# A change to a kernel

A Trainium2 kernel in raw Bass. Each change is traced through the code before it is run; then its result is given, and at the end why.

## The inputs

From the reference program:

~~~python
D_MODEL = 1024
BATCH = 1
SEQ = 512
DEPTH = 2
N_A_LAYERS = DEPTH // 2
N_B_LAYERS = DEPTH - N_A_LAYERS
SSM_GROUP = 16
SSM_GROUPS = D_MODEL // SSM_GROUP
SSM_STATE = 64
SSM_CHUNK = 128
DT_MIN = 1e-3
DT_MAX = 1e-1
HEAD_DIM = 64
N_HEADS = D_MODEL // HEAD_DIM
N_KV_HEADS = N_HEADS // 4
GQA_GROUP = N_HEADS // N_KV_HEADS
WINDOW = 128
ATTN_BLOCK = 128
ROPE_THETA = 500000.0
ROT_DIM = HEAD_DIM // 4
D_FF = 4 * D_MODEL
PLE_DIM = 256
RMS_EPS = 1e-6
NEG_INF = -1e30
RET_HEADS = 8
RET_DK = 64
RET_DV = 128
RET_CHUNK = 128
CONV_W = 1024
CONV_K = 3
MLA_HEADS = 8
MLA_NOPE = 128
MLA_ROPE = 64
MLA_DV = 128
Q_LORA = 384
KV_LORA = 256
ROPE_BASE = 10000.0
EPS = 1e-6
N_EVEN = (DEPTH + 1) // 2
N_ODD = DEPTH // 2
RET_QK = RET_HEADS * RET_DK
RET_V = RET_HEADS * RET_DV
EVEN_SPLITS = (RET_QK, RET_QK, RET_V, RET_V, CONV_W, CONV_W, CONV_W, CONV_W)
EVEN_IN = sum(EVEN_SPLITS)
EVEN_MIX = RET_V + CONV_W
MLA_QK = MLA_NOPE + MLA_ROPE
MLA_V = MLA_HEADS * MLA_DV
def setup_inputs(seed=0):
    out = dict(first_inputs(seed))
    for name, value in second_inputs(seed + 1).items():
        if name != "x":
            out[name + "_2"] = value
    return out
def setup_inputs(seed=0):
    import zlib
    import numpy as np
    out = dict(_drawn_inputs(seed))
    spreads = {}
    factors = {'norm_mix': 3.442,
     'ssm_lambda_re': 8.0,
     'kv_norm': 5.161,
     'attn_sinks': 3.323,
     'norm_ple': 8.0,
     'post_norm_2': 2.852,
     'even_conv_b_2': 8.0,
     'ret_gn_2': 5.016,
     'q_a_norm_2': 8.0,
     'kv_a_norm_2': 4.708}
    for name, (base, spread) in spreads.items():
        noise = np.random.default_rng([zlib.crc32(name.encode()), seed]).standard_normal(out[name].shape)
        drawn = base * np.exp(spread * noise) if base else spread * noise
        out[name] = __import__('jax').numpy.asarray(drawn.astype(out[name].dtype))
    for name, factor in factors.items():
        out[name] = (out[name] * factor).astype(out[name].dtype)
    return out
~~~

## The kernel

This version passes the check below. Parts that the changes do not touch are left out, as marked.

~~~python
from contextlib import ExitStack
import numpy as np
import concourse.bass as bass
from concourse import mybir
F32 = mybir.dt.float32
FR = mybir.dt.float32r
I32 = mybir.dt.int32
ALU = mybir.AluOpType
ACT = mybir.ActivationFunctionType
AX_X = mybir.AxisListType.X
P = 128
TOK = 512
D = 1024
KT = D // P
FF = 4 * D
CHUNKS = FF // D
# ... lines 17 to 19 left out
GR, GH, NST = 64, 16, 64
ST = P // GH
NC = TOK // ST
LEVELS = 6
assert 2 ** LEVELS == NC
SG = 8
NSL = GR // SG
# ... lines 27 to 30 left out
MH, MN, MR = 8, 128, 64
# ... lines 32 to 59 left out
for _name, _n in [("ident", P), ("perm1", P), ("perm2", P), ("permz", P), ("ones", P),
                  ("eps", 1), ("halfpi", 1), ("sgn", 1), ("nsgn", 1), ("inv", 1), ("gam", 4), ("zeta", RH)]:
# ... lines 62 to 77 left out
class Chain:
    def __init__(self, eng, sem):
        self.eng, self.sem, self.n, self.at = eng, sem, 0, None
    def now(self):
        return self.n if self.at is None else self.n + self.at[0] * self.at[1]
    def link(self, ins):
        ins.then_inc(self.sem, 1)
        self.n += 1
        self.eng.wait_ge(self.sem, self.now())
# ... lines 87 to 91 left out
def program(nc, a):
    with ExitStack() as top:
        def sem(name):
            return top.enter_context(nc.semaphore(name))
        def area(stack, name, shape, dt=F32):
            return stack.enter_context(nc.sbuf_tensor(name, shape, dt))
        ps = top.enter_context(nc.psum_tensor("ps", [P, 8, 512], F32))
        NRM, SX, SY, SZ = 4, 5, 6, 7
        raw = area(top, "raw", [P, RING, D])
        cst = area(top, "cst", [P, NCC])
        gp = area(top, "gp", [P, NGC])
        with ExitStack() as s5:
            Wc = area(s5, "Wc", [P, GR, NC])
            Wsn = area(s5, "Wsn", [P, GR, NC])
            bb = area(s5, "bb", [P, 2, GR * GH])
            E = area(s5, "E", [P, 2, SG, P])
            ET = area(s5, "ET", [P, SG, P])
            vsb = area(s5, "vsb", [P, 512])
            z1 = area(s5, "z1", [P, 512])
            z2 = area(s5, "z2", [P, 512])
            z3 = area(s5, "z3", [P, 512])
# ... lines 113 to 130 stand in the diff
            G = area(s5, "G", [P, 2, SG * P])
            yg = area(s5, "yg", [P, 2, 512])
        main = top.enter_context(ExitStack())
        whi = area(main, "whi", [P, RING, D], FR)
        wlo = area(main, "wlo", [P, RING, D], FR)
        h = area(main, "h", [P, KT, TOK])
        rcos = area(main, "rcos", [P, TOK])
        rsin = area(main, "rsin", [P, TOK])
        ev = area(main, "ev", [P, 2, TOK])
        sg = area(main, "sg", [P, TOK])
        sq = area(main, "sq", [P, TOK])
        acc = area(main, "acc", [P, TOK])
        std = area(main, "std", [P, TOK])
        rstd = area(main, "rstd", [P, TOK])
        cols = area(main, "cols", [P, 64])
        X = {}
        def pair(stack, name, tiles=KT):
            X[name] = (area(stack, name + "h", [P, tiles, TOK], FR), area(stack, name + "l", [P, tiles, TOK], FR))
        pair(main, "A")
        with ExitStack() as st:
# ... lines 151 to 154 left out
            with ExitStack() as st2:
                yfm = area(st2, "yfm", [P, KT, ST, NC])
# ... lines 157 to 165 left out
            with ExitStack() as st2:
                q2 = area(st2, "q2", [P, 4, TOK])
                k2 = area(st2, "k2", [P, 4, TOK])
                v2 = area(st2, "v2", [P, NB, D])
# ... lines 170 to 180 left out
        with ExitStack() as st:
# ... lines 182 to 185 left out
            v3 = area(st, "v3", [P, NB, D])
# ... lines 187 to 193 left out
        ysc = nc.dram_tensor("ysc", [NSL, P, 512], F32, kind="Internal").ap()
        raw_in = [sem(f"raw_in{r}") for r in range(RING)]
        hi_ready = sem("hi_ready")
        lo_ready = sem("lo_ready")
        seg_done = sem("seg_done")
        evac = sem("evac")
        x_hi = sem("x_hi")
        x_lo = sem("x_lo")
        to_act = sem("to_act")
        to_dve = sem("to_dve")
        ssq_ready = sem("ssq_ready")
        sq_used = sem("sq_used")
        nrm_ps = sem("nrm_ps")
        nrm_std = sem("nrm_std")
        acc_add = sem("acc_add")
        rope_ps = sem("rope_ps")
        rope_done = sem("rope_done")
        vt_ps = sem("vt_ps")
        vt_done = sem("vt_done")
        silu_done = sem("silu_done")
        dve_ch, act_ch, pool_ch = sem("dve_ch"), sem("act_ch"), sem("pool_ch")
        in_cst, in_lam, in_bc, in_x, in_d = sem("in_cst"), sem("in_lam"), sem("in_bc"), sem("in_x"), sem("in_d")
        in_h, in_p, in_pos = sem("in_h"), sem("in_p"), sem("in_pos")
        in_y = [sem(f"in_y{sl}") for sl in range(NSL)]
        in_a1, in_rt, in_cm = sem("in_a1"), sem("in_rt"), sem("in_cm")
# ... lines 219 to 229 stand in the diff
            sem(n) for n in ("rk_ps", "rs_ps", "rk_sb", "rs_sb", "rkv_ps", "rpv", "r_ps", "r_out"))
        def C(name):
            return cst[:, CC[name]]
        def gain(name, m):
            return gp[:, GC[name].start + m:GC[name].start + m + 1]
        eps = C("eps")
        U1 = 8 * 2 * 2
        U3 = MH * NB
        MSCALE = float(MN + MR) ** -0.5
        LAT_K = {"qb": 3, "kvb": 2}
        squares = (sq, cy)
        def over(x, axis, n):
            x = x.unsqueeze(axis)
            shape = list(x.shape)
            shape[axis] = n
            return x.to_broadcast(shape)
        def by_group(x):
            return x.rearrange("p (g h) -> p g h", h=GH)
        def matrices(eng, ch, out, tr, pw, pi, first, x, z, gs, op):
            def pws(p):
                return over(p[:, first:first + ST, gs].rearrange("p r g -> p g r"), 3, GH)
            def mat(x):
                return over(x[:, gs, :], 2, ST)
            def cols4(x):
                return x.rearrange("p (g r h) -> p g r h", r=ST, h=GH)
# ... lines 255 to 257 left out
        def output_matrices(eng, ch, sl, scratch):
            gs = slice(sl * SG, (sl + 1) * SG)
            return matrices(eng, ch, G[:, sl % 2, :], scratch, pwr, pwi, 1, by_group(bC[:, 0, :]), by_group(bC[:, 1, :]), gs, ALU.subtract)
        finpre = cols[:, 0:KT]
        acc2 = cu[:, 2:]
        block = top.enter_context(nc.Block())
        @block.sync
        def _(sp):
            sp.dma_start(lam[:, :, :], a["lam"]).then_inc(in_lam, 16)
            sp.dma_start(cst[:, :], a["cst"]).then_inc(in_cst, 16)
            sp.dma_start(gp[:, :], a["gp"]).then_inc(in_cst, 16)
            sp.dma_start(bB[:, :, :], a["bc"][:, 0:2, :]).then_inc(in_bc, 16)
            sp.dma_start(u[:, :, :], a["xch"]).then_inc(in_x, 16)
            sp.dma_start(gch[:, :], a["gch"]).then_inc(in_d, 16)
            sp.dma_start(blk[:, :], a["blk"]).then_inc(in_d, 16)
            sp.dma_start(bC[:, :, :], a["bc"][:, 2:4, :]).then_inc(in_bc, 16)
# ... lines 274 to 283 stand in the diff
            sp.dma_start(rcos[:, :].bitcast(I32), a["pos"].partition_broadcast(P)).then_inc(in_pos, 16)
            def back(sl):
                sp.wait_ge(y_out[sl % 2], 16 * (sl // 2 + 1))
                for g in range(SG):
                    sp.dma_start(yfm[GH * g:GH * (g + 1), sl, :, :],
                                 ysc[sl, :, g * NC:(g + 1) * NC].rearrange("(t h) c -> h t c", h=GH)).then_inc(in_y[sl], 16)
            for sl in range(NSL):
                sp.wait_ge(yg_ready, sl + 1)
                sp.dma_start(ysc[sl, :, :], yg[:, sl % 2, :]).then_inc(y_out[sl % 2], 16)
                if sl:
                    back(sl - 1)
            back(NSL - 1)
            sp.dma_start(rmask[:, :, :], a["rmask"]).then_inc(in_rt, 16)
            sp.dma_start(xi[:, :, :], a["xi"]).then_inc(in_rt, 16)
            with sp.Fori(1, NS // RING) as i:
                for r in range(RING):
                    sp.wait_ge(lo_ready, RING * i + (r - RING + 1))
                    sp.dma_start(raw[:, r, :], a["w"][RING * i + r, :, :]).then_inc(raw_in[r], 16)
            for m in range(KT):
                sp.wait_ge(fin, m + 1)
                sp.dma_start(a["out"][m, :, :], h[:, m, :]).then_inc(out_sem, 16)
            sp.wait_ge(out_sem, 16 * KT)
# ... lines 306 to 316 stand in the diff
                ch.link(nc.gpsimd.memset(Wsn[:, gs, 0:1], 0.0))
                for k in range(LEVELS):
                    m = 2 ** k
                    w_r, w_i = (wt[:, k, q, gs].unsqueeze(2).to_broadcast([P, GR // 2, m]) for q in range(2))
                    s1, s2, s3, s4 = (Tf[:, q * 1024:q * 1024 + GR // 2 * m].rearrange("p (g c) -> p g c", c=m) for q in range(4))
                    nc.gpsimd.tensor_tensor(s1, Wc[:, gs, 0:m], w_r, ALU.mult)
                    nc.gpsimd.tensor_tensor(s2, Wsn[:, gs, 0:m], w_i, ALU.mult)
                    nc.gpsimd.tensor_tensor(s3, Wc[:, gs, 0:m], w_i, ALU.mult)
                    ch.link(nc.gpsimd.tensor_tensor(s4, Wsn[:, gs, 0:m], w_r, ALU.mult))
                    nc.gpsimd.tensor_tensor(Wc[:, gs, m:2 * m], s1, s2, ALU.subtract)
                    last = nc.gpsimd.tensor_tensor(Wsn[:, gs, m:2 * m], s3, s4, ALU.add)
                    if k < LEVELS - 1:
# ... lines 329 to 335 stand in the diff
            with pool.Fori(0, NS // RING) as i:
                for r in range(RING):
                    pool.wait_ge(hi_ready, RING * i + r + 1)
                    nc.gpsimd.tensor_tensor(wlo[:, r, :], raw[:, r, :], whi[:, r, :].bitcast(F32), ALU.subtract).then_inc(lo_ready, 1)
        @block.scalar
        def _(act):
            ch = Chain(act, act_ch)
            got = [0]
            nrm = [0]
            xs = [0]
            act.wait_ge(in_lam, 16)
            nc.scalar.activation(tab[:, 0, :], lam[:, 2, :], ACT.Exp).then_inc(tabs, 1)
            act.wait_ge(ang, 1)
            act.wait_ge(in_cst, 32)
            nc.scalar.activation(tab[:, 5, :], tab[:, 1, :], ACT.Exp)
            nc.scalar.activation(tab[:, 6, :], tab[:, 4, :], ACT.Sin)
            ch.link(nc.scalar.activation(tab[:, 7, :], tab[:, 4, :], ACT.Abs))
            nc.scalar.activation(tab[:, 8, :], tab[:, 7, :], ACT.Sin, bias=C("halfpi"), scale=-1.0).then_inc(tabs, 1)
            act.wait_ge(in_x, 16)
            nc.scalar.activation(S[:, :, :], u[:, :, :], ACT.Square).then_inc(sq_x, 1)
            act.wait_ge(ss_ps, 1)
            nc.scalar.activation(ssum[:, 1, :], ps[:, NRM, 0:NC], ACT.Sqrt, bias=eps, scale=1.0 / D).then_inc(std_x, 1)
            for sl in range(NSL):
                if sl:
                    act.wait_ge(v_ps, sl)
                for half in range(2):
                    act.wait_ge(et_ps, 2 * sl + half + 1)
                    nc.scalar.copy(ET[:, 4 * half:4 * half + 4, :], ps[:, 2 + half, :].rearrange("p (g n) -> p g n", g=4)).then_inc(et_sb, 1)
# ... lines 364 to 396 left out
            act.wait_ge(s_ready, NSL)
            for t in range(LEAD):
                split_strip(t, 0)
            for sl in range(NSL):
                act.wait_ge(y_ps, sl + 1)
                if sl >= 2:
                    act.wait_ge(y_out[sl % 2], 16 * (sl // 2))
                nc.scalar.activation(yg[:, sl % 2, :], ps[:, 2 + sl % 2, :], ACT.Gelu_apprx_tanh).then_inc(yg_ready, 1)
# ... lines 405 to 407 left out
            for m in range(KT):
                act.wait_ge(in_y[m], 16 * SG)
                nc.scalar.activation(X["A"][0][:, m, :].rearrange("p (c t) -> p c t", t=ST),
# ... lines 411 to 427 left out
            def mlp(layer):
                root(D)
# ... lines 430 to 450 left out
            def gate(layer):
                root(D)
# ... lines 453 to 470 left out
            root(D)
# ... lines 472 to 518 left out
            root(D)
            nrm[0] += 1
            asked()
            nc.scalar.activation(std[:, :], sq[:, :], ACT.Sqrt, bias=eps, scale=1.0 / D).then_inc(nrm_std, 1)
# ... lines 523 to 563 left out
            def post(name):
# ... lines 565 to 569 left out
                root(D)
# ... lines 571 to 578 left out
            root(D)
# ... lines 580 to 625 left out
        def _(pe):
            nrm = [0]
            pe.wait_ge(in_d, 48)
            pe.wait_ge(in_cst, 32)
            def second_turn(sl):
                pe.wait_ge(z_ready, sl + 1)
                if sl:
                    pe.wait_ge(s_ready, sl)
                nc.tensor.matmul(ps[:, SZ, :], C("permz"), z2[:, :], start=True, stop=True).then_inc(zp, 1)
            def transpose_inputs(sl):
                pe.wait_ge(e_ready, sl + 1)
                for half in range(2):
                    if sl:
                        pe.wait_ge(et_sb, 2 * sl - 1 + half)
                    for g in range(4):
                        last = nc.tensor.transpose(ps[:, 2 + half, g * P:(g + 1) * P], E[:, sl % 2, 4 * half + g, :], C("ident"))
                    last.then_inc(et_ps, 1)
            pe.wait_ge(ss_x, 1)
            nc.tensor.matmul(ps[:, NRM, 0:NC], blk[:, :], ssum[:, 0, :], start=True, stop=True).then_inc(ss_ps, 1)
            transpose_inputs(0)
            for sl in range(NSL):
                pe.wait_ge(c_ready, 1)
                for g in range(SG):
                    gg = sl * SG + g
                    last = nc.tensor.matmul(ps[:, gg // 32, gg % 32 * GH:(gg % 32 + 1) * GH], E[:, sl % 2, g, :], bC[:, 0, gg * GH:(gg + 1) * GH],
                                            start=True, stop=True)
                last.then_inc(e_used, 1)
                if sl:
                    second_turn(sl - 1)
                pe.wait_ge(et_sb, 2 * sl + 2)
                pe.wait_ge(u_ready, 1)
                if sl:
                    pe.wait_ge(v_sb, sl)
                for g in range(SG):
                    last = nc.tensor.matmul(ps[:, SX, g * NC:(g + 1) * NC], ET[:, g, :], u[:, sl * SG + g, :], start=True, stop=True)
                last.then_inc(v_ps, 1)
                if sl + 1 < NSL:
# ... lines 663 to 671 stand in the diff
                    pe.wait_ge(g_ready, sl - 1)
                pe.wait_ge(s_ready, sl + 1)
                if sl >= 2:
# ... lines 675 to 681 stand in the diff
                last.then_inc(y_ps, 1)
            def product(slot, k, bank, xh, xl, first, last):
                w = slice(k * P, (k + 1) * P)
                out = ps[:, bank, :]
                nc.tensor.matmul(out, whi[:, slot, w], xh, start=first, stop=False)
                nc.tensor.matmul(out, whi[:, slot, w], xl, start=False, stop=False)
                return nc.tensor.matmul(out, wlo[:, slot, w], xh, start=False, stop=last)
            def strip(name, l, j, x, xt, step=1, each=None):
                slot, bank = (S0[name] + j) % RING, (OUT0[name] + j) % RING
                pe.wait_ge(lo_ready, S0[name] + l + 1)
                pe.wait_ge(evac, OUT0[name] + l - RING + 1)
                for k in range(KT):
                    if j == 0:
                        pe.wait_ge(x_lo, xt + step * k + 1)
# ... lines 696 to 949 left out
                pe.wait_ge(p_ready, U1 + un + 1)
                if un >= 2:
                    pe.wait_ge(pt_ready, U1 + un - 1)
                transposes(sm3[:, un % SLOTS, :], 2 + un % 2, un % NB + 1).then_inc(pt_ps, 1)
                if un:
                    values3(un - 1)
            values3(U3 - 1)
            strips("oout", "C", XT["oo"])
            norm()
        @block.vector
        def _(dve):
            ch = Chain(dve, dve_ch)
            V = nc.vector
# ... lines 963 to 970 stand in the diff
            V.tensor_tensor(lr, lre, dt, ALU.mult)
            ch.link(V.tensor_tensor(th, lim, dt, ALU.mult))
            def reduce_angle(x, k):
                ch.link(V.tensor_scalar(k, x, 1.0 / TWO_PI, ROUND, ALU.mult, ALU.add))
                ch.link(V.tensor_scalar(k, k, ROUND, None, ALU.subtract))
                for part in (PI_A, PI_B, PI_C):
                    ch.link(V.scalar_tensor_tensor(x, k, -part, x, ALU.mult, ALU.add))
            reduce_angle(th, y)
            V.tensor_scalar(r, th, -PI_IN, PI_IN, ALU.max, ALU.min).then_inc(ang, 1)
            dve.wait_ge(tabs, 2)
            dve.wait_ge(in_cst, 32)
            V.tensor_tensor(ar, mag, cs, ALU.mult)
            V.tensor_tensor(ai, mag, sn, ALU.mult)
            V.tensor_tensor(t1, lre, lre, ALU.mult)
            ch.link(V.tensor_tensor(t2, lim, lim, ALU.mult))
            V.tensor_tensor(den, t1, t2, ALU.add)
            ch.link(V.tensor_scalar(nr, ar, 1.0, None, ALU.subtract))
            V.reciprocal(inv, den)
            V.tensor_tensor(t1, nr, lre, ALU.mult)
            ch.link(V.tensor_tensor(t2, ai, lim, ALU.mult))
            ch.link(V.tensor_tensor(cr, t1, t2, ALU.add))
            V.tensor_tensor(cr, cr, inv, ALU.mult)
            V.tensor_tensor(t1, ai, lre, ALU.mult)
            ch.link(V.tensor_tensor(t2, nr, lim, ALU.mult))
            ch.link(V.tensor_tensor(ci, t1, t2, ALU.subtract))
            ch.link(V.tensor_tensor(ci, ci, inv, ALU.mult))
            V.tensor_scalar(sci, ci, C("nsgn"), None, ALU.mult)
            V.tensor_scalar(nsci, ci, C("sgn"), None, ALU.mult)
            def cmul(o_r, o_i, a_r, a_i, b_r, b_i, s1, s2):
                V.tensor_tensor(s1, a_r, b_r, ALU.mult)
                ch.link(V.tensor_tensor(s2, a_i, b_i, ALU.mult))
                ch.link(V.tensor_tensor(o_r, s1, s2, ALU.subtract))
# ... lines 1003 to 1010 stand in the diff
            ch.link(V.tensor_copy(pwi[:, 1, :], ai))
            m = 1
            while m < ST:
                ab_r, ab_i = (over(pw[:, m, :], 1, m) for pw in (pwr, pwi))
                s1, s2 = (bt[:, k * 256:k * 256 + GR * m].rearrange("p (r g) -> p r g", r=m) for k in range(2))
                cmul(pwr[:, m + 1:2 * m + 1, :], pwi[:, m + 1:2 * m + 1, :], pwr[:, 1:m + 1, :], pwi[:, 1:m + 1, :], ab_r, ab_i, s1, s2)
                m *= 2
            ch.link(V.tensor_scalar(spi[:, :, :], pwi[:, :, :], C("nsgn"), None, ALU.mult))
# ... lines 1019 to 1048 stand in the diff
            b1, b2 = by_group(bB[:, 0, :]), by_group(bB[:, 1, :])
            bb1, bb2, btg = by_group(bb[:, 0, :]), by_group(bb[:, 1, :]), by_group(bt[:, :])
            for o, x, z, s in ((bb1, b1, b2, sci), (bb2, b2, b1, nsci)):
                V.tensor_tensor(o, x, per_group(cr), ALU.mult)
                ch.link(V.tensor_tensor(btg, z, per_group(s), ALU.mult))
# ... lines 1054 to 1059 stand in the diff
                gs = slice(sl * SG, (sl + 1) * SG)
                dve.wait_ge(v_sb, sl + 1)
                dve.wait_ge(w_ready, 2 * sl // NSL + 1)
                V.tensor_tensor(gc(z1[:, :]), Wc[:, gs, :], gc(vsb[:, :]), ALU.mult)
                V.tensor_copy(dec[:, :, 1:NC], over(m8[:, gs], 2, NC - 1))
                dve.wait_ge(vp, sl + 1)
                ch.link(V.tensor_tensor(gc(z2[:, :]), Wsn[:, gs, :], gc(ps[:, SY, :]), ALU.mult))
                ch.link(V.tensor_tensor(z1[:, :], z1[:, :], z2[:, :], ALU.add))
                V.tensor_tensor_scan(z2[:, :], dec[:, :, :].rearrange("p g c -> p (g c)"), z1[:, :], 0.0, ALU.mult, ALU.add).then_inc(z_ready, 1)
            def turn_back(sl):
                gs = slice(sl * SG, (sl + 1) * SG)
                dve.wait_ge(z_ready, sl + 1)
                V.tensor_tensor(gc(z1[:, :]), Wc[:, gs, :], gc(z2[:, :]), ALU.mult)
                dve.wait_ge(zp, sl + 1)
                ch.link(V.tensor_tensor(gc(z3[:, :]), Wsn[:, gs, :], gc(ps[:, SZ, :]), ALU.mult))
                V.tensor_tensor(S[:, gs, 1:NC], gc(z1[:, :])[:, :, 0:NC - 1], gc(z3[:, :])[:, :, 0:NC - 1], ALU.subtract).then_inc(s_ready, 1)
                dve.wait_ge(s_ready, sl + 1)
            def inputs(sl):
                gs = slice(sl * SG, (sl + 1) * SG)
                if sl:
                    dve.wait_ge(e_ready, sl)
                if sl >= 2:
                    dve.wait_ge(et_ps, 2 * sl - 2)
                    dve.wait_ge(e_used, sl - 1)
                matrices(V, ch, E[:, sl % 2, :, :].rearrange("p g n -> p (g n)"), bt[:, :], pwr, spi, 0, bb1, bb2, gs, ALU.add).then_inc(e_ready, 1)
            def outputs(sl):
                if sl > 2:
# ... lines 1087 to 1104 stand in the diff
                turn_back(sl)
            for sl in range(2, NSL):
                outputs(sl)
            dve.wait_ge(g_ready, NSL - 2)
            def ask(ins):
                ins.then_inc(to_act, 1)
                asks[0] += 1
            def answered():
                given[0] += 1
                dve.wait_ge(to_dve, given[0])
            def out_ready(name, o, ends=1):
                dve.wait_ge(seg_done, SEG0[name] + ends * (o + 1))
            def bank(name, o):
                return ps[:, (OUT0[name] + o) % RING, :]
            def low(dst, m, src, g=None):
# ... lines 1120 to 1122 left out
                if g is None:
                    V.tensor_tensor(lo, src, hi, ALU.subtract).then_inc(x_lo, 1)
                else:
                    V.scalar_tensor_tensor(lo, src, g, hi, ALU.mult, ALU.subtract).then_inc(x_lo, 1)
# ... lines 1127 to 1130 left out
            def add_square(last):
                dve.wait_ge(acc_add, adds[0])
                V.tensor_tensor(acc[:, :], acc[:, :], sq[:, :], ALU.add).then_inc(ssq_ready if last else acc_add, 1)
                adds[0] += not last
            def root(dst=rstd):
                nrm[0] += 1
                dve.wait_ge(nrm_std, nrm[0])
                ch.link(V.reciprocal(dst[:, :], std[:, :]))
# ... lines 1139 to 1141 left out
            def rotate(n, src, dst, part_bank, cos, sin, s1, s2):
                V.tensor_tensor(s1, src, cos, ALU.mult)
                dve.wait_ge(rope_ps, n + 1)
                ch.link(V.tensor_tensor(s2, part_bank, sin, ALU.mult))
                V.tensor_tensor(dst, s1, s2, ALU.add).then_inc(rope_done, 1)
# ... lines 1147 to 1149 left out
            for m in range(KT):
# ... lines 1151 to 1154 left out
                V.tensor_tensor(X["A"][1][:, m, :].rearrange("p (c t) -> p c t", t=ST), yfm[:, m, :, :].rearrange("p t c -> p c t"),
                                X["A"][0][:, m, :].bitcast(F32).rearrange("p (c t) -> p c t", t=ST), ALU.subtract).then_inc(x_lo, 1)
            dve.wait_ge(in_pos, 16)
            ch.link(V.tensor_copy(rsin[:, :], rcos[:, :].bitcast(I32)))
            ch.link(V.tensor_scalar(rsin[:, :], rsin[:, :], C("inv"), None, ALU.mult))
# ... lines 1160 to 1164 left out
            for m in range(KT + 1):
# ... lines 1166 to 1172 left out
                if m < KT:
                    dve.wait_ge(evac, OUT0["glu"] + 2 * m + 2)
                    ask(V.tensor_tensor(h[:, m, :], h[:, m, :], ev[:, 0, :], ALU.add))
                    dve.wait_ge(to_act, asks[0])
            def mlp(layer):
                root()
                for kind, c in (("up", 0), ("up", 1), ("down", 0), ("up", 2), ("down", 1), ("up", 3), ("down", 2), ("down", 3)):
                    name = f"{kind}{layer}_{c}"
                    if kind == "up":
                        x = X["AC"[c % 2]]
                        with dve.Fori(0, 8 // RING) as i:
                            for j in range(RING):
# ... lines 1185 to 1188 left out
                                V.tensor_tensor(x[1][:, o, :], sg[:, :], x[0][:, o, :].bitcast(F32), ALU.subtract).then_inc(x_lo, 1)
                        xs[0] += 8
                    elif c < CHUNKS - 1:
                        with dve.Fori(0, 8 // RING) as i:
                            for j in range(RING):
                                o = RING * i + j
                                dve.wait_ge(seg_done, SEG0[name] + o + 1)
                                V.tensor_tensor(h[:, o, :], bank(name, j), h[:, o, :], ALU.add).then_inc(evac, 1)
                    else:
                        dve.wait_ge(evac, OUT0[name])
                        start_sum()
                        for m in range(KT):
                            out_ready(name, m)
                            V.tensor_tensor(h[:, m, :], bank(name, m), h[:, m, :], ALU.add).then_inc(evac, 1)
# ... lines 1203 to 1205 left out
            def gate(layer):
# ... lines 1207 to 1213 left out
                def finish(m):
# ... lines 1215 to 1219 left out
                    else:
# ... lines 1221 to 1223 left out
                        last = V.tensor_tensor(acc2, acc2, cy[:, :], ALU.add)
# ... lines 1225 to 1228 left out
                for m in range(KT + 1):
# ... lines 1230 to 1233 left out
                    if m < KT:
                        answered()
                        ch.link(V.tensor_tensor(ev[:, 1, :], sg[:, :], ple[:, m, :], ALU.mult))
                        ask(V.tensor_tensor(h[:, m, :], h[:, m, :], ev[:, 1, :], ALU.add))
# ... lines 1238 to 1254 left out
            def masked_max(un):
# ... lines 1256 to 1259 left out
                V.tensor_tensor(sm1[:, un % SLOTS, :, :], ps[:, un % 2, :].rearrange("p (n k) -> p n k", n=2), msk, ALU.add).then_inc(sc_out, 1)
                dve.wait_ge(sc_out, un + 1)
                ch.link(V.tensor_reduce(mx, sm1[:, un % SLOTS, :, :], AX_X, ALU.max))
                ch.link(V.tensor_scalar(mm, mx, float(HD) ** -0.5, gain("sink", un // 4 * 2 + un // 2 % 2), ALU.mult, ALU.max))
                ask(V.tensor_scalar(ng, mm, -1.0, None, ALU.mult))
            def normed(un):
# ... lines 1266 to 1268 left out
                ch.link(V.tensor_tensor(dn, rsum, es, ALU.add))
                ch.link(V.reciprocal(rc_, dn))
# ... lines 1271 to 1295 left out
            for m in range(KT):
                out_ready("wo", m)
                V.tensor_tensor(h[:, m, :], bank("wo", m), h[:, m, :], ALU.add).then_inc(evac, 1)
# ... lines 1299 to 1313 left out
            ch.link(V.reciprocal(sq[:, :], std[:, :]))
# ... lines 1315 to 1341 left out
            def masked_scores(jp, b):
# ... lines 1343 to 1345 left out
                V.tensor_tensor(by_chunk(ev[:, 1, :]), by_chunk(ps[:, (SZ, SY)[b], :]), over(rmask[:, hh, :], 1, NB), ALU.mult).then_inc(rs_sb, 1)
            def decayed(jp):
# ... lines 1348 to 1354 left out
                V.tensor_tensor(by_chunk(q2[:, jp, :]), by_chunk(q2[:, jp, :]), over(xi[:, jp, :], 1, NB), ALU.mult)
                masked_scores(jp, 0)
            def states(jp):
# ... lines 1358 to 1360 left out
                for n in range(2, NB):
                    last = V.scalar_tensor_tensor(acc[:, n * P:(n + 1) * P], acc[:, (n - 1) * P:n * P], gam,
                                                  ps[:, SX, (n - 1) * P:n * P], ALU.mult, ALU.add)
# ... lines 1364 to 1366 left out
            def head_out(jp, b):
# ... lines 1368 to 1370 left out
                ch.link(V.reciprocal(std[:, :], std[:, :]))
                ch.link(V.tensor_tensor(std[:, :], ps[:, (SZ, SY)[b], :], std[:, :], ALU.mult))
                V.scalar_tensor_tensor(sgr[:, hh, :], std[:, :], gain("gn", hh), sgr[:, hh, :], ALU.mult, ALU.mult).then_inc(r_out, 1)
            for k in range(8):
# ... lines 1375 to 1386 left out
                ch.link(V.scalar_tensor_tensor(cy[:, :], cu[:, 1:TOK + 1], gain("cw", 8 + k), cy[:, :], ALU.mult, ALU.add))
                ch.link(V.scalar_tensor_tensor(cy[:, :], cu[:, 2:TOK + 2], gain("cw", 16 + k), cy[:, :], ALU.mult, ALU.add))
# ... lines 1389 to 1403 left out
            def post(name, buf, g, ends):
# ... lines 1405 to 1411 left out
                for m in range(KT + 1):
                    if m < KT:
# ... lines 1414 to 1418 left out
                        last = V.tensor_tensor(h[:, m, :], h[:, m, :], ev[:, m % 2, :], ALU.add)
# ... lines 1420 to 1457 left out
            def masked_max3(un):
                n, q0 = (un % NB + 1) * P, 8 * (un % SLOTS)
                dve.wait_ge(sc_ps, U1 + un + 1)
                V.tensor_tensor(sm3[:, un % SLOTS, 0:n], ps[:, un % 2, 0:n], cm[:, TOK - n:TOK], ALU.add).then_inc(sc_out, 1)
                dve.wait_ge(sc_out, U1 + un + 1)
                ch.link(V.tensor_reduce(cols[:, q0:q0 + 1], sm3[:, un % SLOTS, 0:n], AX_X, ALU.max))
                ask(V.tensor_scalar(cols[:, q0 + 1:q0 + 2], cols[:, q0:q0 + 1], -MSCALE, None, ALU.mult))
            def normed3(un):
                n, q0 = (un % NB + 1) * P, 8 * (un % SLOTS)
                answered()
                ch.link(V.reciprocal(cols[:, q0 + 3:q0 + 4], cols[:, q0 + 2:q0 + 3]))
# ... lines 1469 to 1493 left out
def constants():
    f = np.float32
    cst = np.zeros((P, NCC), f)
    cst[:, CC["ident"]] = np.eye(P)
# ... lines 1498 to 1511 left out
    inv = (f(10000.0) ** (-np.arange(0, MR, 2, dtype=f) / f(MR))).astype(f)
    cst[:, CC["inv"]] = inv[np.arange(P) % 32][:, None]
# ... lines 1514 to 1518 left out
    rel = k[None, :] - k[:, None]
    rmask = np.where(rel[:, None, :] >= 0, np.exp(lg[None, :, None] * np.maximum(rel, 0)[:, None, :]), 0.0) * RDK ** -0.5
    xi = np.stack([np.exp(lg[2 * j + (k >= 64)][:, None] * (k[None, :] + 1.0)) for j in range(4)], 1)
    inv1 = (f(500000.0) ** (-np.arange(0, 16, 2, dtype=f) / f(16))).astype(f)
    ang = (np.arange(TOK, dtype=f)[None, :] * inv1[:, None]).astype(f)
    rope1 = np.zeros((P, 2, TOK), f)
    rope1[:, 0] = 1.0
    for b in (0, 64):
        for q in (0, 8):
            rope1[b + q:b + q + 8, 0], rope1[b + q:b + q + 8, 1] = np.cos(ang), np.sin(ang)
    kj, qi = np.arange(256)[None, :], k[:, None] + P
    band = (kj <= qi) & (qi - kj < WIN)
    gen, first = np.where(band, 0.0, NEG), np.where(band & (kj >= P), 0.0, NEG)
# ... lines 1532 to 1538 stand in the diff
    K, M = w.shape
    per = KT // k_tiles
    b = w.reshape(k_tiles, P, M // P // per, per, P).transpose(2, 1, 3, 0, 4).reshape(M // P // per, P, per * k_tiles * P)
    return b if b.shape[2] == D else np.concatenate([b, np.zeros(b.shape[:2] + (D - b.shape[2],), w.dtype)], 2)
def layouts(v):
    consts, diag = constants()
    heads = [(2 * j + b) * GQA + g for j in range(2) for g in range(GQA) for b in range(2)]
    hc = (np.array(heads)[:, None] * HD + np.arange(HD)[None, :]).ravel()
    w = {"proj0": strips_of(v["w_ple_proj"][0], 2), "proj1": strips_of(v["w_ple_proj"][1], 2)}
    glu = strips_of(v["ssm_w_glu"][0])
    w["glu"] = np.stack([glu[8:], glu[:8]], 1).reshape(16, P, D)
    for i in range(2):
        for c in range(CHUNKS):
            w[f"up{i}_{c}"] = strips_of(v["w_up"][i][:, c * D:(c + 1) * D])
            w[f"down{i}_{c}"] = strips_of(v["w_down"][i][c * D:(c + 1) * D])
# ... lines 1554 to 1558 left out
    w["even"] = np.concatenate([ein[:24], np.stack([ein[32:40], ein[40:48], ein[24:32], ein[48:56]], 1).reshape(32, P, D)])
    eo = v["even_w_out_2"][0]
    w["eout"] = np.stack([strips_of(eo[D:]), strips_of(eo[:D])], 1).reshape(16, P, D)
# ... lines 1562 to 1565 left out
    qb = v["w_qb_2"][0].reshape(QL, MH, MN + MR)
    qb = np.concatenate([qb[:, :, :MN].reshape(QL, -1), qb[:, :, MN:].reshape(QL, -1)], 1)
    w["qb"] = strips_of(qb, 3)
    kvb = v["w_kvb_2"][0].reshape(KL, MH, 2 * P)
    w["kvb"] = strips_of(np.concatenate([kvb[:, :, :P].reshape(KL, -1), kvb[:, :, P:].reshape(KL, -1)], 1), 2)
    w["oout"] = strips_of(v["odd_w_out_2"][0])
    def cols(x):
        return x.reshape(-1, P).T
    g = {"mix1": v["norm_mix"][1], "kvn": v["kv_norm"], "mlp0": v["norm_mlp"][0], "mlp1": v["norm_mlp"][1], "ple0": v["norm_ple"][0],
         "ple1": v["norm_ple"][1], "fin": v["norm_final"], "pre0": v["pre_norm_2"][0], "pre1": v["pre_norm_2"][1],
         "post0": v["post_norm_2"][0], "post1": v["post_norm_2"][1], "gn": v["ret_gn_2"][0], "qa": v["q_a_norm_2"][0],
         "kva": v["kv_a_norm_2"][0], "cw": v["even_conv_w_2"][0].reshape(-1), "cb": v["even_conv_b_2"][0]}
    gpack = np.concatenate([cols(g[n]) if n != "sink" else np.broadcast_to(v["attn_sinks"][0][heads][None, :], (P, 16)) for n in GC], 1)
    x = v["x"][0]
    xt = x.reshape(NC, ST, GR, GH)[:, ::-1]
    dup = lambda z: np.concatenate([z, z], 0)
    lam = np.stack([dup(v["ssm_lambda_re"][0].T), dup(v["ssm_lambda_im"][0].T),
                    np.broadcast_to(v["ssm_log_dt"][0][None, :], (P, GR))], 1)
# ... lines 1584 to 1590 stand in the diff
        "xch": xt.transpose(1, 3, 2, 0).reshape(P, GR, NC),
        "xfm": x.T.reshape(KT, P, TOK).transpose(1, 0, 2),
        "p": v["p"][:, 0].transpose(0, 2, 1).reshape(2, 2, P, TOK).transpose(0, 2, 1, 3),
        "pos": v["positions_2"][0],
    }
def kernel(**inputs):
    import concourse.bacc as bacc
    from concourse.bass_utils import run_bass_kernel_spmd as run
    arrays = {k: np.ascontiguousarray(x) for k, x in layouts({k: np.asarray(x) for k, x in inputs.items()}).items()}
    nc = bacc.Bacc("TRN2", target_bir_lowering=False, num_devices=1)
    a = {k: nc.dram_tensor("in_" + k, x.shape, mybir.dt.from_np(x.dtype), kind="ExternalInput").ap() for k, x in arrays.items()}
    a["out"] = nc.dram_tensor("out", (KT, P, TOK), F32, kind="ExternalOutput").ap()
    program(nc, a)
    arrays = {"in_" + k: x for k, x in arrays.items()}
    got = run(nc, [arrays], core_ids=[0]).results[0]["out"]
    return np.ascontiguousarray(got.reshape(D, TOK).T)[None]
~~~

## The check

Each version is built for the chip and then run in the instruction-level simulator with its race detector on. The run must end, and the outputs must be finite and agree with the reference within bounds. A version can fail by a data race, a semaphore race, a deadlock, NaN or inf, wrong values, a read of memory that it has not written, or a refusal by the build. The simulator fills memory that was never written with NaN and refuses most reads of bytes that still belong to an earlier tile. The race detector takes semaphore waits and drains, with what follows from them, as order. Queue order serves between TensorE's matmuls and transposes, except in the row-tile case below; on another engine it does not order a compute instruction's write after an earlier compute instruction's read, whatever the distance. It also counts as data races, when nothing orders them, two engines on one PSUM bank and 32-partition quadrant, reads included; two matmuls from different row tiles of one tiling mode into one bank and quadrant; and two Pool instructions in which different Q7 cores both read or both write the same 16 partitions, the cores being counted from each operand's start partition. A wait on an engine's compute instruction covers its earlier compute instructions. Most reads of SBUF or PSUM bytes last written under another tensor's name are refused, padding included.

## Change 1, to the kernel above

~~~diff
--- before.py
+++ after.py
@@ -113,18 +113,18 @@
             dec = area(s5, "dec", [P, SG, NC])
             lam = area(s5, "lam", [P, 3, GR])
             wt = area(s5, "wt", [P, LEVELS, 2, GR])
-            T = area(s5, "T", [P, ST * GH, GR])
+            T = area(s5, "T", [P, 2, ST * GH, GR // 2])
             S = area(s5, "S", [P, GR, NC])
             u = area(s5, "u", [P, GR, NC])
             bB = area(s5, "bB", [P, 2, GR * GH])
             d16 = area(s5, "d16", [GH, 2, D])
-            tab = area(s5, "tab", [P, 24, GR])
+            tab = area(s5, "tab", [P, 26, GR])
             bC = area(s5, "bC", [P, 2, GR * GH])
             pwr = area(s5, "pwr", [P, ST + 1, GR])
             pwi = area(s5, "pwi", [P, ST + 1, GR])
             spi = area(s5, "spi", [P, ST + 1, GR])
             bt = area(s5, "bt", [P, W8])
-            kst = area(s5, "kst", [P, GH, GR])
+            kst = area(s5, "kst", [P, 2, GH, GR // 2])
             blk = area(s5, "blk", [P, P])
             gch = area(s5, "gch", [P, GR])
             ssum = area(s5, "ssum", [P, 3, NC])
@@ -219,11 +219,12 @@
         fin, out_sem = sem("fin"), sem("out_sem")
         tabs, ang, sq_x, ss_x, ss_ps, std_x, u_ready = (sem(n) for n in ("tabs", "ang", "sq_x", "ss_x", "ss_ps", "std_x", "u_ready"))
         c_ready = sem("c_ready")
-        u_gain, turns, w_ready = sem("u_gain"), sem("turns"), sem("w_ready")
+        u_gain, w_ready = sem("u_gain"), sem("w_ready")
         e_ready, e_used, et_ps, et_sb, v_ps, v_sb, vp, z_ready, zp, s_ready = (
             sem(n) for n in ("e_ready", "e_used", "et_ps", "et_sb", "v_ps", "v_sb", "vp", "z_ready", "zp", "s_ready"))
         g_first = sem("g_first")
-        kst_ready, t_zero, toep, g_ready, y_ps, yg_ready = (sem(n) for n in ("kst_ready", "t_zero", "toep", "g_ready", "y_ps", "yg_ready"))
+        kst_ready, t_zero, g_ready, y_ps, yg_ready = (sem(n) for n in ("kst_ready", "t_zero", "g_ready", "y_ps", "yg_ready"))
+        toep = [sem("toep0"), sem("toep1")]
         y_out = [sem("y_out0"), sem("y_out1")]
         sc_ps, sc_out, p_ready, pt_ps, pt_ready, o_ps, o_out = (sem(n) for n in ("sc_ps", "sc_out", "p_ready", "pt_ps", "pt_ready", "o_ps", "o_out"))
         rk_ps, rs_ps, rk_sb, rs_sb, rkv_ps, rpv, r_ps, r_out = (
@@ -274,10 +275,11 @@
             sp.dma_start(d16[:, :, :], a["d16"]).then_inc(in_d, 16)
             for r in range(RING):
                 sp.dma_start(raw[:, r, :], a["w"][r, :, :]).then_inc(raw_in[r], 16)
-            sp.wait_ge(kst_ready, 1)
             sp.wait_ge(t_zero, 1)
-            for t in range(ST):
-                sp.dma_start(T[GH * (ST - 1 - t):P, GH * t:GH * (t + 1), :], kst[0:GH * (t + 1), :, :]).then_inc(toep, 16)
+            for half in range(2):
+                sp.wait_ge(kst_ready, half + 1)
+                for t in range(ST):
+                    sp.dma_start(T[GH * (ST - 1 - t):P, half, GH * t:GH * (t + 1), :], kst[0:GH * (t + 1), half, :, :]).then_inc(toep[half], 16)
             sp.wait_ge(s_ready, NSL)
             sp.dma_start(ev[:, :, :], a["p"][0, :, :, :]).then_inc(in_p, 16)
             sp.dma_start(h[:, :, :], a["xfm"]).then_inc(in_h, 16)
@@ -306,11 +308,23 @@
         @block.gpsimd
         def _(pool):
             ch = Chain(pool, pool_ch)
+            pool.wait_ge(tabs, 2)
+            turn_r, turn_i, s1, s2, s3 = (tab[:, k, :] for k in range(21, 26))
+            def square_turn(o_r, o_i, w_r, w_i):
+                nc.gpsimd.tensor_tensor(s1, w_r, w_i, ALU.mult)
+                nc.gpsimd.tensor_tensor(s2, w_r, w_r, ALU.mult)
+                ch.link(nc.gpsimd.tensor_tensor(s3, w_i, w_i, ALU.mult))
+                nc.gpsimd.tensor_tensor(o_r, s2, s3, ALU.subtract)
+                ch.link(nc.gpsimd.tensor_tensor(o_i, s1, s1, ALU.add))
+            square_turn(turn_r, turn_i, tab[:, 8, :], tab[:, 6, :])
+            square_turn(turn_r, turn_i, turn_r, turn_i)
+            square_turn(wt[:, 0, 0, :], wt[:, 0, 1, :], turn_r, turn_i)
+            for k in range(1, LEVELS):
+                square_turn(wt[:, k, 0, :], wt[:, k, 1, :], wt[:, k - 1, 0, :], wt[:, k - 1, 1, :])
             pool.wait_ge(sq_x, 1)
             pool.wait_ge(in_d, 48)
             nc.gpsimd.tensor_tensor(u[:, :, :], u[:, :, :], gch[:, :].unsqueeze(2).to_broadcast([P, GR, NC]), ALU.mult).then_inc(u_gain, 1)
-            pool.wait_ge(turns, 1)
-            Tf = T[:, :, :].rearrange("p m g -> p (m g)")
+            Tf = T[:, :, :, :].rearrange("p b m g -> p (b m g)")
             for half in range(2):
                 gs = slice(half * GR // 2, (half + 1) * GR // 2)
                 nc.gpsimd.memset(Wc[:, gs, 0:1], 1.0)
@@ -329,7 +343,7 @@
                         ch.link(last)
                 last.then_inc(w_ready, 1)
                 pool.wait_ge(w_ready, half + 1)
-            nc.gpsimd.memset(T[:, :, :], 0.0).then_inc(t_zero, 1)
+            nc.gpsimd.memset(T[:, :, :, :], 0.0).then_inc(t_zero, 1)
             pool.wait_ge(c_ready, 1)
             for sl in range(2):
                 output_matrices(nc.gpsimd, ch, sl, bB[:, sl, :]).then_inc(g_first, 1)
@@ -663,9 +677,12 @@
                     transpose_inputs(sl + 1)
                 pe.wait_ge(v_sb, sl + 1)
                 nc.tensor.matmul(ps[:, SY, :], C("permz"), vsb[:, :], start=True, stop=True).then_inc(vp, 1)
-            second_turn(NSL - 1)
-            pe.wait_ge(toep, 16 * ST)
+            pe.wait_ge(et_sb, 2 * NSL)
             for sl in range(NSL):
+                if sl == 2:
+                    second_turn(NSL - 1)
+                if sl % (NSL // 2) == 0:
+                    pe.wait_ge(toep[2 * sl // NSL], 16 * ST)
                 if sl < 2:
                     pe.wait_ge(g_first, sl + 1)
                 else:
@@ -675,7 +692,7 @@
                     pe.wait_ge(yg_ready, sl - 1)
                 for g in range(SG):
                     gg = sl * SG + g
-                    nc.tensor.matmul(ps[:, 2 + sl % 2, g * NC:(g + 1) * NC], T[:, :, gg], u[:, gg, :],
+                    nc.tensor.matmul(ps[:, 2 + sl % 2, g * NC:(g + 1) * NC], T[:, gg // (GR // 2), :, gg % (GR // 2)], u[:, gg, :],
                                      start=True, stop=False)
                     last = nc.tensor.matmul(ps[:, 2 + sl % 2, g * NC:(g + 1) * NC], G[:, sl % 2, g * P:(g + 1) * P], S[:, gg, :],
                                             start=False, stop=True)
@@ -963,8 +980,8 @@
             asks, given, nrm, xs = [0], [0], [0], [0]
             def t(k):
                 return tab[:, k, :]
-            dt, lr, th, y, r, mag, sn, cs, ar, ai, den, inv, nr, cr, ci, sci, nsci, t1, t2, m8, w_r, w_i = (
-                t(k) for k in (0, 1, 2, 3, 4, 5, 6, 8, 9, 10, 11, 12, 13, 14, 15, 16, 17, 18, 19, 20, 21, 22))
+            dt, lr, th, y, r, mag, sn, cs, ar, ai, den, inv, nr, cr, ci, sci, nsci, t1, t2, m8 = (
+                t(k) for k in (0, 1, 2, 3, 4, 5, 6, 8, 9, 10, 11, 12, 13, 14, 15, 16, 17, 18, 19, 20))
             lre, lim = lam[:, 0, :], lam[:, 1, :]
             dve.wait_ge(in_lam, 16)
             dve.wait_ge(tabs, 1)
@@ -1003,8 +1020,6 @@
                 V.tensor_tensor(s1, a_r, b_i, ALU.mult)
                 ch.link(V.tensor_tensor(s2, a_i, b_r, ALU.mult))
                 ch.link(V.tensor_tensor(o_i, s1, s2, ALU.add))
-            dve.wait_ge(sq_x, 1)
-            V.tensor_reduce(ssum[:, 0, :], S[:, :, :].rearrange("p g c -> p c g"), AX_X, ALU.add).then_inc(ss_x, 1)
             V.memset(pwr[:, 0, :], 1.0)
             V.memset(pwi[:, 0, :], 0.0)
             V.tensor_copy(pwr[:, 1, :], ar)
@@ -1019,30 +1034,8 @@
             ch.link(V.tensor_tensor(m8, mag, mag, ALU.mult))
             ch.link(V.tensor_tensor(m8, m8, m8, ALU.mult))
             ch.link(V.tensor_tensor(m8, m8, m8, ALU.mult))
-            V.tensor_copy(w_r, cs)
-            ch.link(V.tensor_copy(w_i, sn))
-            def square_turn(o_r, o_i, w_r, w_i):
-                ch.link(V.tensor_tensor(dt, w_r, w_i, ALU.mult))
-                V.tensor_tensor(t1, w_r, w_r, ALU.mult)
-                ch.link(V.tensor_tensor(t2, w_i, w_i, ALU.mult))
-                V.tensor_tensor(o_r, t1, t2, ALU.subtract)
-                return V.tensor_scalar(o_i, dt, 2.0, None, ALU.mult)
-            def turn_by(k):
-                return wt[:, k, 0, :], wt[:, k, 1, :]
-            ch.link(square_turn(w_r, w_i, w_r, w_i))
-            ch.link(square_turn(w_r, w_i, w_r, w_i))
-            ch.link(square_turn(*turn_by(0), w_r, w_i))
-            for k in range(1, LEVELS):
-                last = square_turn(*turn_by(k), *turn_by(k - 1))
-                if k < LEVELS - 1:
-                    ch.link(last)
-            last.then_inc(turns, 1)
-            dve.wait_ge(ss_x, 1)
-            V.memset(S[:, :, 0:1], 0.0)
-            dve.wait_ge(std_x, 1)
-            ch.link(V.reciprocal(ssum[:, 2, :], ssum[:, 1, :]))
-            dve.wait_ge(u_gain, 1)
-            V.tensor_tensor(u[:, :, :], u[:, :, :], over(ssum[:, 2, :], 1, GR), ALU.mult).then_inc(u_ready, 1)
+            dve.wait_ge(sq_x, 1)
+            V.tensor_reduce(ssum[:, 0, :], S[:, :, :].rearrange("p g c -> p c g"), AX_X, ALU.add).then_inc(ss_x, 1)
             dve.wait_ge(in_bc, 32)
             def per_group(x):
                 return over(x, 2, GH)
@@ -1054,6 +1047,12 @@
                 ch.link(V.tensor_tensor(o, o, btg, ALU.add))
             V.tensor_scalar(bC[:, 0, :], bC[:, 0, :], C("sgn"), None, ALU.mult).then_inc(c_ready, 1)
             V.memset(dec[:, :, 0:1], 0.0)
+            dve.wait_ge(ss_x, 1)
+            V.memset(S[:, :, 0:1], 0.0)
+            dve.wait_ge(std_x, 1)
+            ch.link(V.reciprocal(ssum[:, 2, :], ssum[:, 1, :]))
+            dve.wait_ge(u_gain, 1)
+            V.tensor_tensor(u[:, :, :], u[:, :, :], over(ssum[:, 2, :], 1, GR), ALU.mult).then_inc(u_ready, 1)
             def gc(x):
                 return x.rearrange("p (g c) -> p g c", g=SG)
             def scan(sl):
@@ -1087,18 +1086,16 @@
                     dve.wait_ge(g_ready, sl - 2)
                 dve.wait_ge(y_ps, sl - 1)
                 output_matrices(V, ch, sl, bt[:, :]).then_inc(g_ready, 1)
-            inputs(0)
+            dve.wait_ge(in_d, 48)
+            ch.link(V.tensor_tensor(d16[:, 0, :], d16[:, 0, :], d16[:, 1, :], ALU.mult))
+            skip = d16[:, 0, :].rearrange("p (b h g) -> p b h g", b=2, h=GH)
             inputs(1)
             for sl in range(NSL):
-                if sl == NSL - 1:
-                    dve.wait_ge(e_used, NSL)
-                    dve.wait_ge(e_ready, NSL)
-                    ch.link(V.tensor_tensor(bt[0:GH, :], d16[:, 0, :], d16[:, 1, :], ALU.mult))
-                    for b in range(2):
-                        copied = V.tensor_copy(kst[:, :, 32 * b:32 * b + 32].rearrange("p h g -> p g h"), by_group(ps[:, b, :]))
-                    ch.link(copied)
-                    V.tensor_tensor(kst[0:GH, :, :], kst[0:GH, :, :], bt[0:GH, :].rearrange("p (h g) -> p h g", g=GR), ALU.add).then_inc(kst_ready, 1)
-                    dve.wait_ge(kst_ready, 1)
+                if sl in (NSL // 2, NSL - 1):
+                    b = int(sl == NSL - 1)
+                    dve.wait_ge(e_used, NSL // 2 * (b + 1))
+                    ch.link(V.tensor_copy(kst[:, b, :, :].rearrange("p h g -> p g h"), by_group(ps[:, b, :])))
+                    V.tensor_tensor(kst[0:GH, b, :, :], kst[0:GH, b, :, :], skip[:, b, :, :], ALU.add).then_inc(kst_ready, 1)
                 scan(sl)
                 if sl + 2 < NSL:
                     inputs(sl + 2)
@@ -1532,7 +1529,7 @@
     cm = np.zeros((P, TOK), f)
     cm[:, TOK - P:] = np.where(k[None, :] <= k[:, None], 0.0, NEG)
     blk = (k[:, None] // GH == k[None, :] // GH).astype(f)
-    diag = np.repeat(np.eye(GH, dtype=f), GR, 1)
+    diag = np.tile(np.repeat(np.eye(GH, dtype=f), GR // 2, 1), (1, 2))
     return {"cst": cst, "rmask": rmask.astype(f), "xi": xi.astype(f), "rope1": rope1, "msk1": np.stack([first, gen, gen], 1).astype(f),
             "cm": cm, "blk": blk}, diag
 def strips_of(w, k_tiles=KT):
@@ -1584,7 +1581,7 @@
     br, bi = (v[n][0].transpose(1, 0, 2).reshape(NST, -1) for n in ("ssm_b_re", "ssm_b_im"))
     cr, ci = (v[n][0].transpose(2, 0, 1).reshape(NST, -1) for n in ("ssm_c_re", "ssm_c_im"))
     bcp = np.stack([np.concatenate(z, 0) for z in ((br, bi), (bi, br), (cr, ci), (ci, cr))], 1)
-    d16 = np.stack([np.broadcast_to(v["ssm_d"][0].reshape(GR, GH).T.reshape(1, D), (GH, D)), diag], 1)
+    d16 = np.stack([np.broadcast_to(v["ssm_d"][0].reshape(2, GR // 2, GH).transpose(0, 2, 1).reshape(1, D), (GH, D)), diag], 1)
     return consts | {
         "w": np.concatenate([w[n] for n, _, _ in PHASES]), "gp": gpack, "lam": lam, "bc": bcp, "d16": d16,
         "gch": np.tile(v["norm_mix"][0].reshape(GR, GH).T, (ST, 1)),
~~~

### Trace

1. The diff, in order:
   - `T` becomes `[P, 2, 256/2, 32]`-style (`[P, 2, ST * GH, GR // 2]`), `kst` becomes `[P, 2, GH, GR // 2]`, and `tab` grows from 24 to 26 rows.
   - Semaphore `turns` goes, and `toep` becomes a list of two.
   - SP: the Toeplitz DMAs run in two halves on `kst_ready` 1 and 2.
   - Pool: it computes the turn powers into `tab` rows 21 to 25 and `wt`, waiting on `tabs`. The `T` views and the `T` memset are re-indexed.
   - PE: a wait for `et_sb` 16 comes in, `second_turn(7)` moves to output trip 2, and `toep[0]`/`toep[1]` are awaited at trips 0 and 4. The `T` operand is re-indexed.
   - DVE: the square-turn block goes, the `ssum` reduction moves later, and the scaling of `u` moves after `c_ready`.
   - DVE: the line `inputs(0)` is replaced by the `d16` product. The `kst` copies move to trips 4 and 7.
   - Host: `diag` and `d16` take half-major order.

2. Shapes. ST = 128/16 = 8 and NC = 64, so `T` is [128, 2, 128, 32], the same 8192 elements per partition as before. `kst` stays at 1024 elements. `tab` grows by 2 × 64 × 4 = 512 bytes, a small growth. For t = 0 the DMA writes `T[112:128, half, 0:16, :]` from `kst[0:16, half, :, :]`, that is [16, 16, 32] on both sides. For t = 7 it is [128, 16, 32] from `kst[0:128]`. The shapes agree and the partitions lie in dim 0.

3. Does Pool read the angles before they exist? It waits `tabs` 2. ACT's second increment sits on the `tab[:, 8, :]` Sin. `tab[:, 6, :]` was issued before it on the same engine, and a wait on an engine's compute instruction covers its earlier compute instructions. DVE's names stop at row 20 (`m8`), so rows 21 to 25 belong to Pool alone. In `square_turn`, s1, s2 and s3 are written, the third is linked, and then `o_r` and `o_i` are written with the latter linked. The in-place second call reads `turn_r`, `turn_i` before that first link and writes them after it. The level loop reads level k-1 after its link. The value s1 + s1 equals the earlier 2·dt. Nothing is unordered here.

4. Pool's table build uses `wt` under its own order now, so the removed `turns` wait has no consumer left. `Tf` flattens the four-dimensional view to the same 8192 elements, and slices up to q = 3 end at 4096. The memset of `T` follows `pool.wait_ge(w_ready, half + 1)`, which covers the earlier readers of scratch.

5. DVE's moved reduction: `dve.wait_ge(sq_x, 1)` precedes the read of `S`, and `ss_x` is awaited before `S[:, :, 0:1]` is cleared. The scaling of `u` waits `std_x` and `u_gain`. PE needs `ss_x` only before `ss_ps`, and ACT needs `ss_ps` before `std_x`. Pool's `u_gain` needs `sq_x` and `in_d` 48, which three DMAs (`gch`, `blk`, `d16`) supply. No cycle appears: DVE reaches the reduction without needing PE.

6. The `d16` product: the wait `in_d` 48 covers its load, and it is linked before `skip` is read. Host order b, h, g matches the view `(b h g)`. `np.tile` of the eye repeated 32 times gives, per half, 16 × 32 columns with one at h equal to the partition, so the values agree.

7. The `inputs` calls. The old text had `inputs(0)` and then `inputs(1)` before the loop. The new text at that place is:
   `dve.wait_ge(in_d, 48)`
   `ch.link(V.tensor_tensor(d16[:, 0, :], ...))`
   `skip = ...`
   `inputs(1)`
   Is `inputs(0)` called anywhere else? Its definition stands just above, after `turn_back`. Between that definition and the loop only `outputs` is defined. The loop calls `inputs(sl + 2)`, which gives slices 2 to 7. The hunk counts (18 old lines, 16 new) match the printed lines, so no line is hidden. The slice 0 call is gone.

8. `inputs(1)` by hand: `if sl: dve.wait_ge(e_ready, sl)` gives `dve.wait_ge(e_ready, 1)`. Who increments `e_ready`? The printed increment is on the result of `matrices(V, ch, E[...], ...)` inside `inputs`, and the first executed call is this one, whose increment comes after the wait. Pool's printed code increments `g_first`, `t_zero`, `w_ready`, `u_gain`, `lo_ready` and, through `ch.link`, `pool_ch`, and calls `output_matrices` into `G`. The SP printed list has no `e_ready`. So `e_ready` is 0 and DVE stops at this wait.

9. Could another engine release it? PE runs `transpose_inputs(0)`, whose first line is `pe.wait_ge(e_ready, 1)`, also unmet. ACT then waits `et_ps` 1 in its first trip, also unmet. SP waits `kst_ready` 1, which DVE supplies only at trip 4. Pool finishes its own setup and then depends on work that follows. The ACT region after the first copy is left out, but ACT cannot reach it past the `et_ps` wait.

10. The remaining places, briefly. At trip 4 `e_used` 4 means bank 0 holds groups 0 to 31, since gg // 32 is 0 for slices 0 to 3 while PE then writes bank 1. At trip 7 `e_used` 8 covers bank 1. The copy is linked before the add of `skip`. `second_turn(7)` comes before the `g_ready` and `yg_ready` waits of trip 2. DVE's `outputs(2)` comes after `turn_back(7)`, so no cycle forms there, and ACT's wait for `s_ready` 8 is met once that turn is done. PE's `et_sb` 16 covers ACT's last read of banks 2 and 3 before outputs enter them. These would hold if the run reached them.

11. Weighing: the accesses before the stop (Pool's `tab` and `wt`, DVE's `u`, `S` and `d16`) are all ordered by waits found above, so no race stands in front. Every schedule reaches DVE at `e_ready` 1 with the semaphore at 0, and PE, ACT and SP line up behind it. The forecast is a hang from the missing slice 0 call.

Verdict before the run: it deadlocks (chance of passing: 2 in 100).

### Result

The version deadlocked.

~~~text
DeadlockException: Deadlock detected!
simulate(): machine quiescent with 47 timeline(s) still parked — deadlock:
  core 0 I-10514: parked on SemWait { wait: SyncWait { sync_type: semaphore, id: 156, ant_name: Some("e_ready"), wait_mode: sem_ge_imm, wait_value: Some(1), wait_reg: None }, receive_overhead_ns: 7 }
  core 0 I-2804: parked on SemWait { wait: SyncWait { sync_type: semaphore, id: 156, ant_name: Some("e_ready"), wait_mode: sem_ge_imm, wait_value: Some(1), wait_reg: None }, receive_overhead_ns: 29 }
[cut]
~~~

## Trying a fix

Steps 7 and 8 name the fault: both visible rows park on `e_ready` at 1, the value that only the dropped `inputs(0)` raises ahead of `inputs(1)`. The rest is cut. The slice 0 call has to return, before `inputs(1)`, since that call waits for its increment.

~~~diff
--- before.py
+++ after.py
@@ -1087,4 +1087,5 @@
                 dve.wait_ge(y_ps, sl - 1)
                 output_matrices(V, ch, sl, bt[:, :]).then_inc(g_ready, 1)
+            inputs(0)
             dve.wait_ge(in_d, 48)
             ch.link(V.tensor_tensor(d16[:, 0, :], d16[:, 0, :], d16[:, 1, :], ALU.mult))
~~~

The first call skips the wait on `e_ready` and raises it to 1, which releases DVE and PE; later calls again count 2 to 8. No semaphore or space is added. The removed wait for `e_ready` 8 is the main risk, but the links in `scan(6)` cover the last use of `bt` before `outputs(2)` writes it. The two `toep` halves and the moved `second_turn` also trace without a cycle. Left-out lines and overlaid areas leave a small doubt. Chance of passing: 90 in 100.

The patched version passed the check.

The pass confirms that the lost `inputs(0)` was the fault and that no second one hid behind it; the patched version was not run on a chip. The patch cures the fault and keeps every part of the change.

## Why change 1 failed

The rule comes from the code: a `wait_ge` passes only once some instruction has raised the semaphore to its value. Before the change, `inputs(0)` protected these lines: it skips the wait under `if sl:` and gives the first increment, so each later call finds the count that it waits for.

A chip would hang too, since nothing raises the semaphore. The Trainium skill's "Debugging Trainium Hangs" lists unsatisfiable semaphore waits as a cause. A chip run: not run.

The trace in hindsight. The forecast before the first run was right, and steps 7 and 8 decided it. Step 9 followed the PE wait, and the two parked rows fit steps 8 and 9. The patched version keeps the reworked Pool turn powers, the halved Toeplitz DMAs and the late `second_turn(NSL - 1)`, so the doubts closed in steps 3, 4 and 10 are supported by its pass, though no run tested those hunks alone. It also keeps the scaling of `u` where change 1 put it, which supports step 5.

To carry over. When a change reorders setup around a loop whose helper waits on the previous slice's semaphore count, list the calls by slice number and check that the first executed call does not wait for an increment made only by a call that was removed or that now comes after it.
